# A change to a kernel

A Trainium2 kernel in raw Bass. Each change is traced through the code before it is run; then its result is given, and at the end why.

## The inputs

From the reference program:

~~~python
D_MODEL = 1024
BATCH = 1
SEQ = 1024
DEPTH = 2
EPS = 1e-5
ATTN_HEADS = 8
ATTN_KV_HEADS = 2
HEAD_DIM = 64
WINDOW = 128
ATTN_BLOCK = 128
ATTN_WIDTH = ATTN_HEADS * HEAD_DIM
KV_WIDTH = ATTN_KV_HEADS * HEAD_DIM
POOL_WINDOWS = (2, 4, 8, 16)
POOL_GROUPS = 4
POOL_WIDTH = D_MODEL // 2
POOL_GROUP_DIM = POOL_WIDTH // POOL_GROUPS
AP_IN = ATTN_WIDTH + 2 * KV_WIDTH + POOL_WIDTH
AP_OUT = ATTN_WIDTH + POOL_WIDTH
SSD_INNER = 2 * D_MODEL
SSD_HEAD_DIM = 64
SSD_HEADS = SSD_INNER // SSD_HEAD_DIM
SSD_GROUPS = 4
SSD_STATE = 128
SSD_CONV = 4
SSD_CHUNK = 128
SSD_CONV_DIM = SSD_INNER + 2 * SSD_GROUPS * SSD_STATE
SSD_IN = 2 * SSD_INNER + 2 * SSD_GROUPS * SSD_STATE + SSD_HEADS
FFN_HIDDEN = -(-8 * D_MODEL // (3 * 256)) * 256
N_EVEN = (DEPTH + 1) // 2
N_ODD = DEPTH // 2
kernel_name = "hybrid_swa_sink_pool_ssd_trunk"
_drawn_inputs = setup_inputs
def setup_inputs(seed: int = 0) -> dict:
    key = jax.random.key(seed)
    ks = jax.random.split(key, 24)
    f32 = jnp.float32
    def nrm(k, shape, scale):
        return jax.random.normal(k, shape, f32) * scale
    x = jax.random.normal(ks[0], (BATCH, SEQ, D_MODEL), f32)
    mix_norm_w = 1.0 + nrm(ks[1], (DEPTH, D_MODEL), 0.1)
    ap_w_in = nrm(ks[2], (N_EVEN, D_MODEL, AP_IN), D_MODEL ** -0.5)
    ap_sinks = nrm(ks[3], (N_EVEN, ATTN_HEADS), 0.5)
    pool_w = nrm(ks[4], (N_EVEN, POOL_GROUPS, POOL_GROUP_DIM, POOL_GROUP_DIM), POOL_GROUP_DIM ** -0.5)
    pool_scale = 1.0 + nrm(ks[5], (N_EVEN, POOL_WIDTH), 0.1)
    ap_w_out = nrm(ks[6], (N_EVEN, AP_OUT, D_MODEL), AP_OUT ** -0.5)
    ssd_w_in = nrm(ks[7], (N_ODD, D_MODEL, SSD_IN), D_MODEL ** -0.5)
    ssd_conv_w = nrm(ks[8], (N_ODD, SSD_CONV, SSD_CONV_DIM), SSD_CONV ** -0.5)
    ssd_conv_b = nrm(ks[9], (N_ODD, SSD_CONV_DIM), 0.02)
    dt0 = jnp.exp(jax.random.uniform(ks[10], (N_ODD, SSD_HEADS), f32, math.log(1e-3), math.log(1e-1)))
    ssd_dt_bias = dt0 + jnp.log(-jnp.expm1(-dt0))
    ssd_A_log = jnp.log(jax.random.uniform(ks[11], (N_ODD, SSD_HEADS), f32, 1.0, 16.0))
    ssd_D = 1.0 + nrm(ks[12], (N_ODD, SSD_HEADS), 0.1)
    ssd_norm_w = 1.0 + nrm(ks[13], (N_ODD, SSD_INNER), 0.1)
    ssd_w_out = nrm(ks[14], (N_ODD, SSD_INNER, D_MODEL), SSD_INNER ** -0.5)
    ffn_norm_w = 1.0 + nrm(ks[15], (DEPTH, D_MODEL), 0.1)
    w_gate = nrm(ks[16], (DEPTH, D_MODEL, FFN_HIDDEN), D_MODEL ** -0.5)
    w_up = nrm(ks[17], (DEPTH, D_MODEL, FFN_HIDDEN), D_MODEL ** -0.5)
    w_down = nrm(ks[18], (DEPTH, FFN_HIDDEN, D_MODEL), FFN_HIDDEN ** -0.5)
    final_norm_w = 1.0 + nrm(ks[19], (D_MODEL,), 0.1)
    return {"x": x, "mix_norm_w": mix_norm_w, "ap_w_in": ap_w_in, "ap_sinks": ap_sinks,
            "pool_w": pool_w, "pool_scale": pool_scale, "ap_w_out": ap_w_out,
            "ssd_w_in": ssd_w_in, "ssd_conv_w": ssd_conv_w, "ssd_conv_b": ssd_conv_b,
            "ssd_dt_bias": ssd_dt_bias, "ssd_A_log": ssd_A_log, "ssd_D": ssd_D,
            "ssd_norm_w": ssd_norm_w, "ssd_w_out": ssd_w_out, "ffn_norm_w": ffn_norm_w,
            "w_gate": w_gate, "w_up": w_up, "w_down": w_down, "final_norm_w": final_norm_w}
def setup_inputs(seed=0):
    import zlib
    import numpy as np
    out = dict(_drawn_inputs(seed))
    spreads = {}
    factors = {'ap_sinks': 8.0, 'ssd_conv_b': 2.99}
    for name, (base, spread) in spreads.items():
        noise = np.random.default_rng([zlib.crc32(name.encode()), seed]).standard_normal(out[name].shape)
        drawn = base * np.exp(spread * noise) if base else spread * noise
        out[name] = __import__('jax').numpy.asarray(drawn.astype(out[name].dtype))
    for name, factor in factors.items():
        out[name] = (out[name] * factor).astype(out[name].dtype)
    return out
~~~

## The kernel

This version passes the check below. Parts that the changes do not touch are left out, as marked.

~~~python
from contextlib import ExitStack
import concourse.bass as bass
from concourse import mybir
F32 = mybir.dt.float32
F32R = mybir.dt.float32r
ALU = mybir.AluOpType
ACT = mybir.ActivationFunctionType
AX_X = mybir.AxisListType.X
P = 128
EPS = 1e-5
NEG = -1e30
WINDOWS = (2, 4, 8, 16)
# ... lines 13 to 22 left out
    def count(self, name, more=0):
        v = self.n[name] + more
        return v if self.i is None or not self.per.get(name) else self.i * self.per[name] + v
    def add(self, name, k=1):
        self.n[name] += k
# ... lines 28 to 35 left out
class Order:
    def __init__(self, names):
        self.at = {name: i + 1 for i, name in enumerate(names)}
        assert len(self.at) == len(names)
        self.total, self.seen = len(names), 0
    def count(self, layer, *name):
        return layer * self.total + self.at[name]
    def step(self, layer, *name):
        self.seen += 1
        assert self.seen == self.count(layer, *name), (self.seen, layer, name)
LATE_SUM = {5: "T1", 6: "T2", 7: "T3", 4: "T4"}
FIRST_PAIR = ("M1g", "M2g", "M1u", "M2u", "M5g", "M6g", "M3g", "M7g", "M5u", "M6u", "M4g", "M3u", "M7u")
TILE_ORDER = (0, 1, 2, 4, 3, 5, 6, 7)
NEXT_PAIR = ("M2g", "M5g", "M6g", "M3g", "M7g", "M1u", "M4g", "M2u", "M5u", "M6u", "M3u", "M7u")
def trunk(nc, x, mix_norm_w, ap_w_in, ap_sinks, pool_w, pool_scale, ap_w_out, ssd_w_in, ssd_conv_w,
          ssd_conv_b, ssd_dt_bias, ssd_A_log, ssd_D, ssd_norm_w, ssd_w_out, ffn_norm_w, w_gate, w_up,
          w_down, final_norm_w, out):
    S, DM = x.shape[1], x.shape[2]
    NT = S // P
    NK = DM // P
# ... lines 56 to 62 left out
    SH = ssd_D.shape[1]
# ... lines 64 to 84 left out
    with ExitStack() as ctx:
        def sb(name, shape, dt=F32):
            return ctx.enter_context(nc.sbuf_tensor(name, shape, dt))
        def sem(name):
            return ctx.enter_context(nc.semaphore(name))
        xres = sb("xres", [P, NT, DM])
        xn_at = nc.sbuf_base
        xres_at = xn_at - 4 * NT * DM
        xn_hi = sb("xn_hi", [P, NK, S], F32R)
        xn_lo = sb("xn_lo", [P, NK, S], F32R)
# ... lines 95 to 100 left out
        ident = sb("ident", [P, P])
# ... lines 102 to 105 left out
        sink, dt_bias, exp_a, p_scale = small[:, 0:8], small[:, 8:40], small[:, 40:72], small[:, 72:76]
        ssq, std, rstd = small[:, 76:84], small[:, 84:92], small[:, 92:100]
        row_max, neg_max, row_sum, sink_exp = (
            [small[:, a + 4 * r:a + 4 * r + 4] for r in range(3)] for a in (100, 112, 124, 136))
# ... lines 110 to 117 stand in the diff
            n = 1
# ... lines 119 to 122 left out
        ps = ctx.enter_context(nc.psum_tensor("ps", [P, 8, BANK], F32))
        def pair(n):
            return ps[:, 2 * (n % 2):2 * (n % 2) + 2, :]
        def flat(ap):
            return ap.rearrange("p a b -> p (a b)")
        def f(ap):
            return ap.bitcast(F32)
# ... lines 130 to 167 left out
        H2 = NK // 2
        PRODUCT_UNIT = {1: 2, 2: 8, 5: 13, 6: 12, 3: 5, 7: 9, 4: 10}
        norm_wf, norm_wp = unit_at("norm_wf", 7, 0, [DM]), at("norm_wp", 4 * S, [DM])
        xs_n = [unit_at(f"xs_n{i}", 8 + i, 0, [DM]) for i in range(2)]
# ... lines 172 to 174 left out
        wdt = unit_at("wdt", 3, 0, [NK, SH])
        wdt_two = unit_at("wdt_two", 3, NK * SH, [NK, 2 * SH], F32R)
        wdt_hi, wdt_lo = wdt_two[:, :, 0:SH], wdt_two[:, :, SH:]
        ones = unit_at("ones", 3, 3 * NK * SH, [P], F32R)
        fold = unit_at("fold", 3, 3 * NK * SH + P, [SH])
        dtT = unit_at("dtT", 4, 0, [S])
        wv = {"g": unit_at("wv_g", 0, 0, [NK, 2 * P]), "u": unit_at("wv_u", 3, 0, [NK, 2 * P])}
# ... lines 182 to 221 left out
        parked_x = nc.dram_tensor("parked_x", (NT, P, DM), F32, kind="Internal").ap()
# ... lines 223 to 232 left out
        def pT_banks(j):
# ... lines 234 to 239 stand in the diff
            return t2_pairs[layer]["gu".index(m)][:, 0, :]
        def bank_b(layer, m):
            return t2_pairs[layer]["gu".index(m)][:, 1, :]
# ... lines 243 to 287 left out
            def count(self, more=0):
                return self.n + more if self.i is None else self.i * self.per + (self.n + more)
# ... lines 290 to 318 left out
        comb_hi_order = Order([("B11", 0), ("B21", 0), ("B11", 1), ("B21", 1), ("B11", 2), ("B21", 2), ("B12", 0), ("B22", 0),
# ... lines 320 to 322 left out
                               ("T3", 2), ("T3", 3), ("T4", 0), ("T4", 1), ("T4", 2), ("T4", 3)])
        comb_lo_order = Order([("B22", 0), ("T1", 0), ("T2", 0), ("B22", 1), ("T1", 1), ("B22", 2),
                               ("B22", 3), ("T1", 2), ("T1", 3), ("T2", 1), ("T2", 2), ("T2", 3),
# ... lines 326 to 331 stand in the diff
        def q_pair(p, m):
            return Q_BLOCKS[2 * p + "gu".index(m)]
        def q_blocks(g, n):
            return (bc_ + g, cc_ + g) if n == "bc" else tuple(xc + g * BG + 2 * int(n[1]) + i for i in range(2))
        def q_rows(g, n):
# ... lines 337 to 342 stand in the diff
            first = (2, 6)[i] if i < 2 else (2, 0, 6, 4)[(i - 2) % 4]
            return ps[:, first:first + 2, :]
# ... lines 345 to 362 left out
        q_copy_order = Order([(0, n) for n in ("M1g", "M1u", "M5g", "M6g", "M5u", "M6u")]
                             + [(p, n) for p in range(1, NQ - 1) for n in ("M1g", "M5g", "M6g", "M1u", "M5u", "M6u")]
                             + [(NQ - 1, n) for n in ("M1g", "M5g", "M6g")])
# ... lines 366 to 380 stand in the diff
        M1_TILES = (0, 1, 2, 7, 4, 5, 6, 3)
# ... lines 382 to 384 left out
        add_order = Order(adds)
# ... lines 386 to 402 left out
        def nt_banks(tt):
            return ps[:, 4:6, :] if tt % 2 else ps[:, 0:2, :]
        LAST = 3
        def down_count(layer, j, p, t_=3):
# ... lines 407 to 415 left out
        x_loaded = [sem(f"x_loaded{t}") for t in range(NT)]
        norm_w_loaded, const_loaded, wdt_loaded = sem("norm_w_loaded"), sem("const_loaded"), sem("wdt_loaded")
# ... lines 418 to 431 left out
        parked = [sem("parked0"), sem("parked1")]
# ... lines 433 to 443 left out
        down_full, down_added = sem("down_full"), sem("down_added")
        nt_full, nt_split = sem("nt_full"), sem("nt_split")
        wdt_hi_done, wdt_split = sem("wdt_hi_done"), sem("wdt_split")
        dts_v, dts_a = sem("dts_v"), sem("dts_a")
        gc_ready = sem("gc_ready")
        bc_loaded = [sem("bc_loaded0"), sem("bc_loaded1")]
        bc_hi_done, bc_lo_done, bc_full = sem("bc_hi_done"), sem("bc_lo_done"), sem("bc_full")
        q_loaded = {"g": sem("q_g_loaded"), "u": sem("q_u_loaded")}
        q_turn_full, q_val_ready = sem("q_turn_full"), sem("q_val_ready")
        q_turn_hi, q_turn_lo, q_pool_done = sem("q_turn_hi"), sem("q_turn_lo"), sem("q_pool_done")
        q_sum_ready, q_hi_done, q_lo_done = sem("q_sum_ready"), sem("q_hi_done"), sem("q_lo_done")
        q_full, q_copied, q_c_ready = sem("q_full"), sem("q_copied"), sem("q_c_ready")
        dt_rows_full, dtT_ready = sem("dt_rows_full"), sem("dtT_ready")
# ... lines 457 to 463 stand in the diff
        cb_freed, xdt_ready, m_ready = sem("cb_freed"), sem("xdt_ready"), sem("m_ready")
# ... lines 465 to 481 left out
        def _(sp):
# ... lines 483 to 527 left out
            def ffn(layer):
# ... lines 529 to 582 left out
                for s in range(5, SLICES):
                    load_slice(s // NP, s % NP)
                    if s in parts:
                        sp.wait_ge(h_ready, h_order.count(layer, NP - 1, "S3"))
# ... lines 587 to 597 stand in the diff
                        tt = back[s]
                        q = TILE_ORDER.index(tt)
# ... lines 600 to 602 left out
                        sp.dma_start(xres[:, tt, :], parked_x[tt]).then_inc(x_loaded[tt], 16)
            w_in = ssd_w_in[0]
            blocks = w_in[:, 0:(dtc // P) * P].rearrange("(k p) (j c) -> p k j c", p=P, c=P)
# ... lines 606 to 613 stand in the diff
                sp.dma_start(conv_rows[g * NCB + k], row_buffer(i)).then_inc(row_stored[i % 4], 16)
# ... lines 615 to 620 left out
            def q_stage():
# ... lines 622 to 631 left out
                for p in range(NQ - 1):
# ... lines 633 to 639 left out
                    else:
                        sp.dma_start(wdt[:, :, :], w_in[:, dtc:dtc + SH].rearrange("(k p) c -> p k c", p=P))\
                            .then_inc(wdt_loaded, 16)
                    store_row(row_at(p, "u", 1))
# ... lines 644 to 649 stand in the diff
# ... lines 650 to 658 left out
                if g == 0:
                    sp.wait_ge(q_lo_done, q_lo_order.count(0, NQ - 1, "M4g"))
# ... lines 661 to 686 left out
                for k in range(3, GP):
# ... lines 688 to 701 stand in the diff
# ... lines 702 to 704 left out
            for tt in range(4):
                sp.wait_ge(final_ready, tt + 1)
                sp.dma_start(out[0, tt * P:(tt + 1) * P, :], xres[:, tt, :]).then_inc(stored, 16)
            sp.wait_ge(final_ready, NT - 1)
            sp.dma_start(out[0, (NT - 2) * P:(NT - 1) * P, :], xres[:, NT - 2, :]).then_inc(stored, 16)
            sp.wait_ge(final_ready, NT)
            sp.dma_start(out[0, (NT - 1) * P:, BANK:], xres[:, NT - 1, BANK:]).then_inc(stored, 16)
        @block.gpsimd
        def _(pool):
# ... lines 714 to 834 left out
            def q_stage():
                def q_lo_of(p, mn):
                    m, n = mn[2], int(mn[1])
                    pool.wait_ge(q_hi_done, q_hi_order.count(0, p, mn))
                    v = wv[m]
                    src = {1: v[:, 0:H2, 0:P], 2: v[:, H2:, 0:P], 4: v[:, H2:, P:]}.get(n, q_val[n][:, :, :])
                    pool.tensor_tensor(q_lo[n][:, :, :], src, f(q_hi[n][:, :, :]), ALU.subtract).then_inc(q_lo_done, 1)
                    q_lo_order.step(0, p, mn)
                def q_sum(p, m, n):
# ... lines 844 to 850 stand in the diff
# ... lines 851 to 861 left out
                def turn_lo1(i):
                    cols = slice(i * P, (i + 1) * P)
                    pool.wait_ge(q_turn_hi, q_turn_hi_order.count(0, "T1", i))
                    pool.wait_ge(q_val_ready, q_val_order.count(0, "T2", i))
                    pool.tensor_tensor(t1_lo[:, :, cols], t1_new[:, :, cols], f(t1_hi[:, :, cols]), ALU.subtract)\
                        .then_inc(q_pool_done, 1)
                    q_pool_order.step(0, "T1", i)
                def turn_t4(i):
                    cols = slice(i * P, (i + 1) * P)
                    pool.wait_ge(q_val_ready, q_val_order.count(0, "T2", i))
# ... lines 872 to 874 left out
                def turn_lo3(i):
                    cols = slice(BANK + i * P, BANK + (i + 1) * P)
                    pool.wait_ge(q_turn_hi, q_turn_hi_order.count(0, "T3", i))
# ... lines 878 to 901 stand in the diff
                turn_t4(1)
                q_lo_of(0, "M1g")
# ... lines 904 to 912 left out
                for p in range(1, NQ):
                    last = p == NQ - 1
                    q_lo_of(p, "M1g")
# ... lines 916 to 928 stand in the diff
                        q_lo_of(p, "M2u")
# ... lines 930 to 933 left out
            def ssd_group(g, last=False):
                piece = in_group(g)
                if g == 0:
                    pool.wait_ge(q_c_ready, q_c_order.count(0, NQ - 2, "22u"))
# ... lines 938 to 983 left out
        def _(act):
# ... lines 985 to 1030 left out
            def table(function):
                act.activation(scratch, eps[:, :], function)
# ... lines 1033 to 1328 left out
            def tap0(i):
# ... lines 1330 to 1345 left out
            def row_silu(i):
                act.wait_ge(taps_done, i + 1)
                act.activation(row_buffer(i), row_buffer(i), ACT.Silu).then_inc(row_done, 1)
            def q_stage():
                def q_hi_of(p, mn):
                    m, n = mn[2], int(mn[1])
                    if m == "u":
                        act.wait_ge(q_full, q_order.count(0, p, f"M{n}g"))
                    elif p:
                        act.wait_ge(q_full, q_order.count(0, p - 1, f"M{n}u"))
# ... lines 1356 to 1362 stand in the diff
                        src = q_val[n][:, :, :]
                    act.activation(q_hi[n][:, :, :], src, ACT.Copy).then_inc(q_hi_done, 1)
                    q_hi_order.step(0, p, mn)
                def q_copy(p, mn):
# ... lines 1367 to 1370 left out
                        act.wait_ge(q_c_ready, q_c_order.count(0, p - 1, blk))
# ... lines 1372 to 1378 stand in the diff
                    turn_split(act.activation(xn_hi[:, 0:H2, cols], lo_k, ACT.Copy), "B12", i)
                    turn_split(act.activation(xn_hi[:, H2:, cols], hi_k, ACT.Copy), "B22", i)
                def turn_hi(n, i):
                    c1, c2 = slice(i * P, (i + 1) * P), slice(BANK + i * P, BANK + (i + 1) * P)
                    dst, src = {"T1": (t1_hi[:, :, c1], t1_new[:, :, c1]), "T2": (comb_hi[:, :, c1], comb_val[:, :, c1]),
                                "T3": (comb_hi[:, :, c2], comb_val[:, :, c2]), "T4": (t4_hi[:, :, c1], t4_val[:, :, c1])}[n]
                    if n == "T4":
                        act.wait_ge(q_pool_done, q_pool_order.count(0, "T4", i))
                    else:
                        act.wait_ge(q_val_ready, q_val_order.count(0, n, i))
                    turn_split(act.activation(dst, src, ACT.Copy), n, i)
# ... lines 1390 to 1407 stand in the diff
                table(ACT.Silu)
                q_hi_of(0, "M1g")
# ... lines 1410 to 1444 left out
                for p in range(1, NQ - 1):
# ... lines 1446 to 1469 left out
                    q_hi_of(p + 1, "M6g")
                    tap0(row_at(p, "u", 1))
                    q_hi_of(p + 1, "M3g")
                    q_hi_of(p + 1, "M7g")
                p = NQ - 1
                q_copy(p, "M1g")
                row_silu(row_at(p - 1, "u", 1))
                act.wait_ge(wdt_loaded, 16)
                act.activation(wdt_hi, wdt[:, :, :], ACT.Copy).then_inc(wdt_hi_done, 1)
                tap0(row_at(p - 1, "u", 2))
# ... lines 1480 to 1493 stand in the diff
                act.wait_ge(dts_v, 3)
                act.activation(gda_hi[:, :].rearrange("p (g c h) -> p g c h", g=G, h=HG),
                               D[6][:, :, :].rearrange("p c (g h) -> p g c h", h=HG), ACT.Copy).then_inc(dts_a, 1)
# ... lines 1497 to 1598 left out
        def _(pe):
# ... lines 1600 to 1617 left out
            def transposed(p, src):
                p = p.rearrange("p a (b c) -> p (a b) c", c=P)
                for k in range(NK):
                    ins = pe.transpose(p[:, k, :], src[:, k * P:(k + 1) * P], ident[:, :])
                t.add("tile")
                return ins
# ... lines 1624 to 1650 left out
            def plain_T(tt):
# ... lines 1652 to 1654 left out
                if tt == 0:
                    pe.wait_ge(down_added, add_order.count(0, "M7", 1, 0, 1))
                elif tt == 1:
                    pe.wait_ge(down_added, add_order.count(0, "M7", 3, 0, 1))
                transposed(nt_banks(tt), xs_n[tt % 2]).then_inc(nt_full, 1)
            def turn_T(i):
# ... lines 1661 to 1670 stand in the diff
                p_hi, p_lo = split_of(piece)
                tok = slice(half * BANK, (half + 1) * BANK)
# ... lines 1673 to 1676 left out
            def column_sums(dst, piece, half, part, blocks=range(NK)):
                w = split_of(piece)[part == 1]
                x_ = xn_lo if part == 2 else xn_hi
                tok = slice(half * BANK, (half + 1) * BANK)
# ... lines 1681 to 1696 left out
            def rows(bank, n, parts, first=True, last=True, ready=None):
                tok, col = slice(n // 2 * P, (n // 2 + 1) * P), slice(n % 2 * BANK, (n % 2 + 1) * BANK)
# ... lines 1699 to 1989 left out
            def bc_sums(i, half, part, blocks=range(NK)):
                dst = row_banks(i)[:, half, :]
                w, x_ = (bc_hi, bc_lo)[part == 1][i], (xn_hi, xn_lo)[part == 2]
                tok = slice(half * BANK, (half + 1) * BANK)
                for k in blocks:
                    ins = pe.matmul(dst, w[:, k, :], x_[:, k, tok], start=part == 0 and k == 0,
                                    stop=part == 2 and k == NK - 1, skip_group_check=True)
                return ins
            def q_product(p, mn):
                m, n = mn[2], int(mn[1])
                pe.wait_ge(q_hi_done, q_hi_order.count(0, p, mn))
# ... lines 2001 to 2007 stand in the diff
                    pe.wait_ge(taps_done, (row_at(p - 1, m, 1) if p else "gu".index(m)) + 1)
# ... lines 2009 to 2026 left out
                if (p, m) == (0, "g") and n in LATE_SUM:
# ... lines 2028 to 2033 left out
                    if n == 7:
                        pe.wait_ge(q_pool_done, q_pool_order.count(0, "T3", 0))
# ... lines 2036 to 2042 left out
            def dt_rows(half):
# ... lines 2044 to 2059 stand in the diff
                ins.then_inc(dt_full, 1)
# ... lines 2061 to 2070 left out
            def q_stage():
                pe.wait_ge(bc_lo_done, 2)
                pe.wait_ge(nt_split, NT // 2)
                pe.wait_ge(down_added, add_order.count(0, "M3", 0, 4, 1))
# ... lines 2075 to 2080 left out
                pe.wait_ge(down_added, add_order.count(0, "M3", 2, 4, 1))
                bc_sums(1, 0, 0)
                turn_T(2)
# ... lines 2084 to 2097 stand in the diff
                for p in range(1, NQ - 1):
                    q_product(p, "M1g")
# ... lines 2100 to 2112 left out
                p = NQ - 1
                q_product(p, "M1g")
# ... lines 2115 to 2127 stand in the diff
            def ssd_group(g, last=False):
# ... lines 2129 to 2140 left out
                def token_major(c):
                    tok = slice(c * P, (c + 1) * P)
# ... lines 2143 to 2152 left out
                    for b in range(BG):
# ... lines 2154 to 2160 stand in the diff
                    decay_sum_rows()
                    pe.wait_ge(taps_done, row_at(NQ - 1, "g", 1) + 1)
                    token_major(0)
                    pe.wait_ge(taps_done, row_at(NQ - 1, "g", 2) + 1)
# ... lines 2165 to 2174 left out
                for c in range(NT):
                    tok = slice(c * P, (c + 1) * P)
# ... lines 2177 to 2239 left out
        def _(dve):
# ... lines 2241 to 2314 left out
            def ffn(layer, outs):
# ... lines 2316 to 2337 left out
                    value(dve.tensor_tensor(t1_val[:, :, c2], lo_k, comb_val[:, :, c1], ALU.subtract), "T1", i)
# ... lines 2339 to 2342 left out
                    value(dve.tensor_tensor(comb_val[:, :, c1], hi_k, t1_val[:, :, c2], ALU.subtract), "T2", i)
                def tail_t3(i):
                    lo_k, hi_k, c1, c2 = views(i)
                    value(dve.tensor_tensor(comb_val[:, :, c2], hi_k, comb_val[:, :, c2], ALU.subtract), "T3", i)
# ... lines 2347 to 2349 left out
                    low(dve.tensor_tensor(xn_lo[:, H2:, c2], hi_k, f(xn_hi[:, H2:, c2]), ALU.subtract), "B22", i)
# ... lines 2351 to 2353 left out
                    value(dve.tensor_tensor(t4_val[:, :, c1], t4_val[:, :, c1], comb_val[:, :, c1], ALU.subtract), "T4", i)
# ... lines 2355 to 2372 left out
                    low(dve.tensor_tensor(t4_lo[:, :, c1], t4_val[:, :, c1], f(t4_hi[:, :, c1]), ALU.subtract), "T4", i)
# ... lines 2374 to 2471 left out
                def add_down(n, t_, first, half):
                    j, tt = DOWN.index(n), first + t_
# ... lines 2474 to 2480 stand in the diff
                    dve.tensor_tensor(dst, down_banks(layer, j)[t_], dst, ALU.add).then_inc(down_added, 1)
                    add_order.step(layer, n, t_, first, half)
                def final(tt):
                    if tt == NT - 1:
                        normed(4, tt, xres[:, tt, BANK:], norm_wp, cols=slice(BANK, DM)).then_inc(final_ready, 1)
                    else:
                        normed(4, tt, xres[:, tt, :], norm_wp).then_inc(final_ready, 1)
                def plain(tt):
                    if tt >= 6:
                        dve.wait_ge(q_turn_full, tt - 5)
# ... lines 2491 to 2493 left out
                def plain_lo(tt):
                    tok = slice(tt * P, (tt + 1) * P)
# ... lines 2496 to 2568 left out
            def q_stage(last_norm):
                def value(ins, *name):
                    ins.then_inc(q_val_ready, 1)
                    q_val_order.step(0, *name)
                def low(ins, *name):
# ... lines 2574 to 2580 stand in the diff
                    dve.wait_ge(q_turn_hi, q_turn_hi_order.count(0, "B22", i))
                    dve.wait_ge(x_parked[0], 16 * 4)
                    value(dve.tensor_tensor(t1_new[:, :, c1], lo_k, comb_val[:, :, c1], ALU.subtract), "T1", i)
                    dve.wait_ge(q_val_ready, q_val_order.count(0, "T1", i))
                    value(dve.tensor_tensor(comb_val[:, :, c1], hi_k, t1_new[:, :, c1], ALU.subtract), "T2", i)
                    value(dve.tensor_tensor(comb_val[:, :, c2], hi_k, comb_val[:, :, c2], ALU.subtract), "T3", i)
                def turn_rests(i):
                    lo_k, hi_k, c1, c2 = views(i)
                    dve.wait_ge(q_turn_hi, q_turn_hi_order.count(0, "B22", i))
                    low(dve.tensor_tensor(xn_lo[:, 0:H2, c2], lo_k, f(xn_hi[:, 0:H2, c2]), ALU.subtract), "B12", i)
                    low(dve.tensor_tensor(xn_lo[:, H2:, c2], hi_k, f(xn_hi[:, H2:, c2]), ALU.subtract), "B22", i)
# ... lines 2592 to 2600 left out
                def q_block(p, blk, m):
                    n, c = {"11": (2, 1), "12": (3, 6), "22": (7, 5)}[blk]
                    dve.wait_ge(q_copied, q_copy_order.count(0, p, f"M{c}{m}"))
                    dve.wait_ge(q_full, q_order.count(0, p, f"M{n}{m}"))
                    dst = q_bank(m, "22") if blk == "22" else q_bank(m, n)
                    dve.tensor_tensor(dst, q_bank(m, n), q_tmp[blk + m][:, :], ALU.add).then_inc(q_c_ready, 1)
                    q_c_order.step(0, p, blk + m)
                def taps(i):
                    g, k = ROWS[i]
                    full, row = flat(row_banks(i)), row_buffer(i)
                    dve.wait_ge(tap0_done, i + 1)
                    for shift in range(1, CONV):
                        tap = GC_TAP + k * CONV + CONV - 1 - shift
                        ins = dve.scalar_tensor_tensor(row[:, shift:], full[:, 0:S - shift], gconst[:, g, tap:tap + 1],
                                                       row[:, shift:], ALU.mult, ALU.add)
                        if shift < CONV - 1:
                            step(ins)
                        else:
                            ins.then_inc(taps_done, 1)
# ... lines 2620 to 2629 stand in the diff
                taps(1)
# ... lines 2631 to 2647 left out
                for p in range(1, NQ - 1):
# ... lines 2649 to 2657 left out
                    taps(row_at(p, "u", 1))
                p = NQ - 1
# ... lines 2660 to 2671 stand in the diff
                    return d[:, :, :].rearrange("p c (g h) -> p g c h", h=HG)
# ... lines 2673 to 2677 left out
                step(dve.tensor_tensor(dtv[:, :, :], ps[:, 4, 0:NT * SH].rearrange("p (c s) -> p c s", s=SH),
# ... lines 2679 to 2691 stand in the diff
                step(dve.tensor_tensor(lu[:, :, :], lu[:, :, :], eq[:, :, :], ALU.add))
# ... lines 2693 to 2696 left out
                dve.wait_ge(dts_a, 4)
# ... lines 2698 to 2704 left out
# ... lines 2705 to 2710 stand in the diff
# ... lines 2711 to 2822 left out
            def ssd_group(g, last=False):
# ... lines 2824 to 2904 left out
# ... lines 2905 to 2912 stand in the diff
# ... lines 2913 to 2952 left out
~~~

## The check

Each version is built for the chip and then run in the instruction-level simulator with its race detector on. The run must end, and the outputs must be finite and agree with the reference within bounds. A version can fail by a data race, a semaphore race, a deadlock, NaN or inf, wrong values, a read of memory that it has not written, or a refusal by the build. The simulator fills memory that was never written with NaN and refuses most reads of bytes that still belong to an earlier tile.

## Change 1, to the kernel above

~~~diff
--- before.py
+++ after.py
@@ -110,8 +110,10 @@
         rms = small[:, 148:156]
         inv_count, one_col, neg_sink = small[:, 156:172], small[:, 172:173], sb("neg_sink", [P, 8])
         scratch = small[:, 173:174]
+        if nc.sbuf_base % 64:
+            sb("shared_pad", [P, 8])
         shared_at = nc.sbuf_base
-        assert shared_at % 32 == 0
+        assert shared_at % 64 == 0
         SHARED = 12 * S
         sb("shared", [P, SHARED])
         def at(name, start, shape, dt=F32, origin=shared_at):
@@ -234,6 +236,8 @@
             return pair(j) if j >= 2 * NT - 2 else ps[:, 4:6, :]
         def turn_banks(layer, q):
             return t2_pairs[layer][q % 2] if q < 6 else ps[:, 2 * q - 8:2 * q - 6, :]
+        def turn_at(i):
+            return ps[:, 3:8:4, :] if i == 2 else nt_banks(4 + i % 3)
         def tail_banks(layer, i):
             return turn_banks(layer, TILE_ORDER.index(4 + i))
         def bank_a(layer, m):
@@ -326,6 +330,7 @@
                                ("T3", 1), ("T3", 2), ("T3", 3), ("T4", 0), ("T4", 1), ("T4", 2), ("T4", 3)])
         comb_pool_order = Order([("T3lo", 0)])
         NQ = 6
+        TURNS = (0, 2, 1, 3)
         Q_FIRST = FIRST_PAIR
         Q_BLOCKS = [(0, "x0"), (0, "x1")] + [(g, n) for g in range(1, G) for n in ("bc", "x0", "x1")]
         assert len(Q_BLOCKS) == 2 * NQ - 1
@@ -337,6 +342,8 @@
             return [(g, k) for k in ((0, 1) if n == "bc" else (2 + 2 * int(n[1]), 3 + 2 * int(n[1])))]
         ROWS = [(0, 0), (0, 1)] + [r for g, n in Q_BLOCKS for r in q_rows(g, n)]
         assert sorted(ROWS) == [(g, k) for g in range(G) for k in range(NCB)]
+        def q_load_count(p, m):
+            return sum(32 if q_pair(q, m)[1] == "bc" else 16 for q in range(p + 1))
         def row_at(p, m, blk):
             return 2 + 4 * p + 2 * "gu".index(m) + blk - 1
         def row_banks(i):
@@ -366,15 +373,17 @@
         q_c_order = Order([(0, n) for n in ("11g", "11u", "12g", "22g", "12u", "22u")]
                           + [(p, n) for p in range(1, NQ - 1) for n in ("11g", "12g", "22g", "11u", "12u", "22u")]
                           + [(NQ - 1, n) for n in ("11g", "12g", "22g")])
-        q_val_order = Order([(n, i) for i in range(4) for n in ("T1", "T2", "T3")])
+        q_val_order = Order([(n, i) for i in TURNS for n in ("T1", "T2", "T3")])
         q_turn_hi_order = Order([(n, i) for i in range(4) for n in ("B11", "B21")]
-                                + [(n, i) for i in range(4) for n in ("V12", "B12", "B22", "T1", "T2")]
+                                + [(n, i) for i in range(3) for n in ("V12", "B12", "B22")]
+                                + [(n, 0) for n in ("T1", "T2")] + [(n, 3) for n in ("V12", "B12", "B22")]
+                                + [(n, i) for i in TURNS[1:] for n in ("T1", "T2")]
                                 + [(n, i) for n in ("T3", "T4") for i in range(4)])
-        q_turn_lo_order = Order([(n, i) for i in range(4) for n in ("B12", "B22")]
+        q_turn_lo_order = Order([(n, i) for i in TURNS for n in ("B12", "B22")]
                                 + [("T2", i) for i in range(4)] + [("T3", i) for i in range(1, 4)]
                                 + [("T4", i) for i in range(4)])
-        q_pool_order = Order([("T1", i) for i in range(4)] + [("T4", i) for i in range(4)] + [("T3", 0)])
-        BC_SLICES = (40, 44)
+        q_pool_order = Order([("T1", i) for i in TURNS] + [("T4", i) for i in range(4)] + [("T3", 0)])
+        BC_SLICES = (17, 20)
         DOWN = ("M1", "M2", "M5", "M6", "M4", "M7", "M3")
         ADDS_TO = {"M1": ((4, 0), (4, 1), (0, 0), (0, 1)), "M2": ((4, 0),), "M5": ((4, 1), (0, 1)),
                    "M6": ((4, 1), (0, 0), (0, 1)), "M4": ((0, 0),), "M7": ((0, 0), (0, 1)), "M3": ((4, 1),)}
@@ -457,7 +466,7 @@
         tap0_done, taps_done, row_done = sem("tap0_done"), sem("taps_done"), sem("row_done")
         row_stored = [sem(f"row_stored{i}") for i in range(4)]
         rows_loaded = [sem("rows_loaded0"), sem("rows_loaded1")]
-        x_parked, x_back = [sem("x_parked0"), sem("x_parked1")], sem("x_back")
+        x_parked = [sem("x_parked0"), sem("x_parked1")]
         cb_full, xsT_full = sem("cb_full"), sem("xsT_full")
         sumT_ready, sums_stored = sem("sumT_ready"), sem("sums_stored")
         decay_loaded = [sem("decay_loaded0"), sem("decay_loaded1")]
@@ -587,11 +596,11 @@
                         for b in range(*parts[s]):
                             sp.dma_start(hidden[NP - 1][:, b * BANK:(b + 1) * BANK], h_set[:, b * BANK:(b + 1) * BANK])\
                                 .then_inc(h_stored, 16)
-                    if layer == 0 and s in (30, 31):
-                        i = s - 30
+                    if layer == 0 and s in (12, 13):
+                        i = s - 12
                         cols = ssd_w_in[0][:, (bc_, cc_)[i] * P:((bc_, cc_)[i] + 1) * P].rearrange("(k p) c -> p k c", p=P)
                         sp.dma_start(bc_raw[i][:, :, :], cols).then_inc(bc_loaded[i], 16)
-                    if layer == 0 and s == 55:
+                    if layer == 0 and s == 26:
                         sp.wait_ge(bc_lo_done, 2)
                         load_q(0, "g")
                     if s in back:
@@ -606,8 +615,13 @@
             rows = ssd_w_out[0].rearrange("(j p) n -> p j n", p=P)
             def load_q(p, m):
                 g, n = q_pair(p, m)
-                for h, b in enumerate(q_blocks(g, n)):
-                    sp.dma_start(wv[m][:, :, h * P:(h + 1) * P], blocks[:, :, b, :]).then_inc(q_loaded[m], 16)
+                first, second = q_blocks(g, n)
+                if second == first + 1:
+                    cols = w_in[:, first * P:(first + 2) * P].rearrange("(k p) c -> p k c", p=P)
+                    sp.dma_start(wv[m][:, :, :], cols).then_inc(q_loaded[m], 16)
+                else:
+                    sp.dma_start(wv[m][:, :, 0:P], blocks[:, :, first, :]).then_inc(q_loaded[m], 16)
+                    sp.dma_start(wv[m][:, :, P:], blocks[:, :, second, :]).then_inc(q_loaded[m], 16)
             def store_row(i):
                 g, k = ROWS[i]
                 sp.wait_ge(row_done, i + 1)
@@ -644,6 +658,9 @@
                     store_row(row_at(p, "u", 2))
             ffn(0)
             q_stage()
+            def load_back(*tiles):
+                for tt in tiles:
+                    sp.dma_start(xres[:, tt, :], parked_x[tt]).then_inc(x_loaded[tt], 16)
             def ssd_group(g):
                 piece = in_group(g)
                 def load_decay(c):
@@ -688,14 +705,21 @@
                     load_piece(k)
                     for c in DECAY_AFTER_PIECE.get(k, ()):
                         load_decay(c)
-                    if g == 0 and k == 5:
+                    if g == 0 and k == 3:
+                        sp.wait_ge(gc_ready, 1)
+                        load_back(0, 1)
+                    if g == 0 and k == 4:
                         store_row(row_at(NQ - 1, "g", 1))
                         store_row(row_at(NQ - 1, "g", 2))
-                        sp.wait_ge(gc_ready, 1)
+                        load_back(2)
+                    if g == 0 and k == 5:
+                        load_back(3)
+                    if g == 0 and k == 6:
                         for i in range(4):
                             sp.wait_ge(row_stored[i], 16 * ((len(ROWS) - 1 - i) // 4 + 1))
-                        for tt in range(NT):
-                            sp.dma_start(xres[:, tt, :], parked_x[tt]).then_inc(x_back, 16)
+                        load_back(4, 5)
+                if g == 0:
+                    load_back(6, 7)
                 t.add("chunk", NT)
                 t.add("out", 2 * NT)
             t = Tally(chunk=0, out=2 * NT)
@@ -844,7 +868,7 @@
                     v = wv[m]
                     a11, a12, a21, a22 = v[:, 0:H2, 0:P], v[:, H2:, 0:P], v[:, 0:H2, P:], v[:, H2:, P:]
                     if n == 5:
-                        pool.wait_ge(q_loaded[m], 32 * (p + 1))
+                        pool.wait_ge(q_loaded[m], q_load_count(p, m))
                     if m == "u":
                         pool.wait_ge(q_full, q_order.count(0, p, f"M{n}g"))
                     elif p:
@@ -878,24 +902,33 @@
                     pool.tensor_tensor(comb_lo[:, :, cols], comb_val[:, :, cols], f(comb_hi[:, :, cols]), ALU.subtract)\
                         .then_inc(q_pool_done, 1)
                     q_pool_order.step(0, "T3", i)
+                def step_weights():
+                    pool.wait_ge(wdt_hi_done, 1)
+                    pool.tensor_tensor(wdt_lo, wdt[:, :, :], f(wdt_hi), ALU.subtract).then_inc(wdt_split, 1)
+                    pool.memset(f(ones[:, :]), 1.0).then_inc(wdt_split, 1)
+                    pool.tensor_tensor(fold[0:2 * SH, :], ident[0:2 * SH, 0:SH], ident[0:2 * SH, SH:2 * SH], ALU.add)\
+                        .then_inc(wdt_split, 1)
                 def sums_and_lo(p, m):
                     q_sum(p, m, 5)
                     q_sum(p, m, 6)
                     q_lo_of(p, "M5" + m)
+                    if p == NQ - 1:
+                        step_weights()
                     q_sum(p, m, 3)
                     q_lo_of(p, "M6" + m)
                     q_lo_of(p, "M3" + m)
                     q_sum(p, m, 7)
                     q_lo_of(p, "M7" + m)
+                pool.wait_ge(q_turn_full, 3)
                 q_sum(0, "g", 5)
+                turn_lo1(0)
                 q_sum(0, "g", 6)
+                turn_lo1(2)
                 q_sum(0, "g", 3)
+                turn_lo1(1)
+                q_lo_of(0, "M5g")
+                q_lo_of(0, "M6g")
                 q_sum(0, "g", 7)
-                q_lo_of(0, "M5g")
-                turn_lo1(0)
-                q_lo_of(0, "M6g")
-                turn_lo1(1)
-                turn_lo1(2)
                 turn_lo1(3)
                 q_lo_of(0, "M3g")
                 turn_t4(0)
@@ -916,13 +949,7 @@
                     q_lo_of(p - 1, "M4u")
                     q_lo_of(p, "M2g")
                     sums_and_lo(p, "g")
-                    if last:
-                        pool.wait_ge(wdt_hi_done, 1)
-                        pool.memset(f(ones[:, :]), 1.0).then_inc(wdt_split, 1)
-                        pool.tensor_tensor(wdt_lo, wdt[:, :, :], f(wdt_hi), ALU.subtract).then_inc(wdt_split, 1)
-                        pool.tensor_tensor(fold[0:2 * SH, :], ident[0:2 * SH, 0:SH], ident[0:2 * SH, SH:2 * SH], ALU.add)\
-                            .then_inc(wdt_split, 1)
-                    else:
+                    if not last:
                         q_lo_of(p, "M1u")
                     q_lo_of(p, "M4g")
                     if not last:
@@ -1356,7 +1383,7 @@
                     elif n in (1, 2):
                         act.wait_ge(bc_full, 1)
                     if n in (1, 2, 4):
-                        act.wait_ge(q_loaded[m], 32 * (p + 1))
+                        act.wait_ge(q_loaded[m], q_load_count(p, m))
                         src = {1: wv[m][:, 0:H2, 0:P], 2: wv[m][:, H2:, 0:P], 4: wv[m][:, H2:, P:]}[n]
                     else:
                         act.wait_ge(q_sum_ready, q_sum_order.count(0, p, m, n))
@@ -1372,7 +1399,7 @@
                     act.activation(q_tmp[blk][:, :], q_bank(m, n), ACT.Copy).then_inc(q_copied, 1)
                     q_copy_order.step(0, p, mn)
                 def turn_first(i):
-                    lo_k, hi_k = (nt_banks(4 + i)[:, r, :].rearrange("p (k c) -> p k c", c=P) for r in range(2))
+                    lo_k, hi_k = (turn_at(i)[:, r, :].rearrange("p (k c) -> p k c", c=P) for r in range(2))
                     cols = slice(BANK + i * P, BANK + (i + 1) * P)
                     act.wait_ge(q_turn_full, i + 1)
                     turn_split(act.activation(comb_val[:, :, cols], lo_k, ACT.Copy), "V12", i)
@@ -1390,18 +1417,18 @@
                 for tt in range(4, NT):
                     last_square(0, tt)
                 turn_first(0)
+                turn_first(1)
+                turn_first(2)
                 act.wait_ge(x_parked[0], 16 * 4)
                 turn_hi("T1", 0)
                 turn_hi("T2", 0)
-                q_hi_of(0, "M5g")
-                turn_first(1)
+                turn_first(3)
+                turn_hi("T1", 2)
+                turn_hi("T2", 2)
                 turn_hi("T1", 1)
                 turn_hi("T2", 1)
+                q_hi_of(0, "M5g")
                 q_hi_of(0, "M6g")
-                turn_first(2)
-                turn_hi("T1", 2)
-                turn_hi("T2", 2)
-                turn_first(3)
                 turn_hi("T1", 3)
                 turn_hi("T2", 3)
                 q_hi_of(0, "M3g")
@@ -1480,14 +1507,13 @@
                 q_hi_of(p, "M4g")
                 q_copy(p, "M5g")
                 row_silu(row_at(p - 1, "u", 2))
+                act.activation(exp_a, exp_a, ACT.Exp).then_inc(dts_a, 1)
                 q_copy(p, "M6g")
                 act.wait_ge(q_full, q_order.count(0, p, "M2g"))
                 hi(Piece(SSD0))
-                table(ACT.Exp)
-                tap0(row_at(p, "g", 1))
                 act.wait_ge(dts_v, 1)
                 act.activation(D[2][:, :, :], D[1][:, :, :], ACT.Exp, scale=-1.0).then_inc(dts_a, 1)
-                act.activation(exp_a, exp_a, ACT.Exp).then_inc(dts_a, 1)
+                tap0(row_at(p, "g", 1))
                 act.wait_ge(dts_v, 2)
                 act.activation(D[4][:, :, :], D[3][:, :, :], ACT.Ln).then_inc(dts_a, 1)
                 hi(Piece(SSD0 + 1))
@@ -1661,10 +1687,16 @@
                 pe.wait_ge(xn_ready, t.count("tile", 1))
                 if i < 2:
                     pe.wait_ge(nt_split, i + 3)
+                elif i == 2:
+                    pe.wait_ge(down_added, add_order.count(0, "M3", 3, 4, 1))
                 else:
-                    pe.wait_ge(q_turn_lo, q_turn_lo_order.count(0, "B22", i - 2))
-                    pe.wait_ge(q_val_ready, q_val_order.count(0, "T3", i - 2))
-                transposed(nt_banks(4 + i), xs_n[i % 2]).then_inc(q_turn_full, 1)
+                    pe.wait_ge(q_turn_lo, q_turn_lo_order.count(0, "B22", 0))
+                    pe.wait_ge(q_val_ready, q_val_order.count(0, "T3", 0))
+                p = turn_at(i)
+                for k in range(NK):
+                    ins = pe.transpose(p[:, k // H2, k % H2 * P:(k % H2 + 1) * P], xs_n[i % 2][:, k * P:(k + 1) * P], ident[:, :])
+                t.add("tile")
+                ins.then_inc(q_turn_full, 1)
             def split_of(piece):
                 return [w[piece.slot][:, :].rearrange("p (k c) -> p k c", c=P) for w in (w_hi, w_lo)]
             def columns(dst, piece, half, blocks=range(NK)):
@@ -2001,7 +2033,7 @@
                 if n == 1 and p:
                     pe.wait_ge(taps_done, row_at(p - 1, m, 2) + 1)
                 elif n == 1:
-                    i = 2 + "gu".index(m)
+                    i = {"g": 3, "u": 1}[m]
                     pe.wait_ge(q_turn_lo, q_turn_lo_order.count(0, "B22", i))
                     pe.wait_ge(q_val_ready, q_val_order.count(0, "T3", i))
                 elif n == 2:
@@ -2044,16 +2076,17 @@
                 tok = slice(half * BANK, (half + 1) * BANK)
                 for k in range(NK):
                     if k:
-                        pe.matmul(ps[0:SH, 4 + half, :], wdt_hi[:, k, :], xn_lo[:, k, tok], start=False, stop=False,
+                        pe.matmul(ps[0:SH, 6 + half, :], wdt_hi[:, k, :], xn_lo[:, k, tok], start=False, stop=False,
                                   skip_group_check=True)
-                    ins = pe.matmul(ps[0:2 * SH, 4 + half, :], wdt_two[:, k, :], xn_hi[:, k, tok], start=k == 0,
+                    ins = pe.matmul(ps[0:2 * SH, 6 + half, :], wdt_two[:, k, :], xn_hi[:, k, tok], start=k == 0,
                                     stop=k == NK - 1, skip_group_check=True)
                     if k == 0:
-                        pe.matmul(ps[0:SH, 4 + half, :], wdt_hi[:, k, :], xn_lo[:, k, tok], start=False, stop=False,
+                        pe.matmul(ps[0:SH, 6 + half, :], wdt_hi[:, k, :], xn_lo[:, k, tok], start=False, stop=False,
                                   skip_group_check=True)
                 return ins
             def folds():
                 pe.wait_ge(dtT_ready, 1)
+                pe.wait_ge(taps_done, row_at(NQ - 2, "u", 2) + 1)
                 for tt in range(NT):
                     ins = pe.matmul(ps[:, 4, tt * SH:(tt + 1) * SH], dtT[0:2 * SH, tt * P:(tt + 1) * P], fold[0:2 * SH, :],
                                     start=True, stop=True)
@@ -2084,14 +2117,15 @@
                 bc_sums(1, 0, 1)
                 bc_sums(1, 0, 2)
                 turn_T(3)
-                pe.wait_ge(down_added, add_order.count(0, "M3", 3, 4, 1))
                 pe.wait_ge(q_turn_hi, q_turn_hi_order.count(0, "B22", 3))
+                pe.wait_ge(q_turn_lo, q_turn_lo_order.count(0, "B22", 2))
+                pe.wait_ge(q_val_ready, q_val_order.count(0, "T3", 2))
                 bc_sums(0, 1, 0)
                 bc_sums(0, 1, 1)
                 bc_sums(1, 1, 0)
-                bc_sums(1, 1, 1)
                 pe.wait_ge(q_turn_lo, q_turn_lo_order.count(0, "B22", 3))
                 bc_sums(0, 1, 2).then_inc(bc_full, 1)
+                bc_sums(1, 1, 1)
                 bc_sums(1, 1, 2).then_inc(bc_full, 1)
                 for mn in Q_FIRST:
                     q_product(0, mn)
@@ -2115,13 +2149,13 @@
                 q_product(p - 1, "M4u")
                 q_product(p, "M2g")
                 q_product(p, "M5g")
-                q_product(p, "M6g")
                 pe.wait_ge(wdt_split, 3)
-                pe.wait_ge(taps_done, row_at(p - 1, "u", 2) + 1)
+                pe.wait_ge(taps_done, row_at(p - 1, "u", 1) + 1)
                 dt_rows(0)
                 dt_rows(1).then_inc(dt_rows_full, 1)
+                q_product(p, "M6g")
+                folds()
                 q_product(p, "M3g")
-                folds()
                 q_product(p, "M7g")
             ffn(0)
             q_stage()
@@ -2154,7 +2188,6 @@
                         ins = pe.transpose(ps[:, XS, b * P:(b + 1) * P], yx[:, b, tok], ident[:, :])
                     ins.then_inc(xsT_full, 1)
                 if g == 0:
-                    pe.wait_ge(taps_done, row_at(NQ - 2, "u", 1) + 1)
                     z_half(0)
                     q_product(NQ - 1, "M4g")
                     z_half(1)
@@ -2474,7 +2507,7 @@
                     dst = xres[:, tt, half * BANK:(half + 1) * BANK]
                     dve.wait_ge(down_full, down_count(layer, j, NP - 1, t_))
                     if n == "M1":
-                        dve.wait_ge(x_loaded[tt], 16 * (layer + 2))
+                        dve.wait_ge(x_loaded[tt], 16 * (2 + 2 * layer))
                     else:
                         dve.wait_ge(down_added, max(add_order.count(layer, q, t_, first, half) for q in DOWN[:j]
                                                     if (first, half) in ADDS_TO[q]))
@@ -2574,7 +2607,7 @@
                     ins.then_inc(q_turn_lo, 1)
                     q_turn_lo_order.step(0, *name)
                 def views(i):
-                    lo_k, hi_k = (nt_banks(4 + i)[:, r, :].rearrange("p (k c) -> p k c", c=P) for r in range(2))
+                    lo_k, hi_k = (turn_at(i)[:, r, :].rearrange("p (k c) -> p k c", c=P) for r in range(2))
                     return lo_k, hi_k, slice(i * P, (i + 1) * P), slice(BANK + i * P, BANK + (i + 1) * P)
                 def turn_sums(i):
                     lo_k, hi_k, c1, c2 = views(i)
@@ -2620,10 +2653,10 @@
                 turn_sums(0)
                 turn_rests(0)
                 last_norm()
+                turn_sums(2)
+                turn_rests(2)
                 turn_sums(1)
                 turn_rests(1)
-                turn_rests(2)
-                turn_sums(2)
                 turn_rests(3)
                 turn_sums(3)
                 taps(0)
@@ -2660,12 +2693,11 @@
                 taps(row_at(p - 1, "u", 2))
                 q_block(p, "11", "g")
                 dve.wait_ge(dt_rows_full, 1)
-                dve.tensor_copy(dtT[0:2 * SH, :], flat(ps[:, 4:6, :])[0:2 * SH, :]).then_inc(dtT_ready, 1)
-                q_block(p, "12", "g")
-                step_sizes(lambda: q_block(p, "22", "g"), lambda: taps(row_at(p, "g", 1)))
-                taps(row_at(p, "g", 2))
+                dve.tensor_copy(dtT[0:2 * SH, :], flat(ps[:, 6:8, :])[0:2 * SH, :]).then_inc(dtT_ready, 1)
+                step_sizes(lambda: q_block(p, "12", "g"), lambda: q_block(p, "22", "g"), lambda: taps(row_at(p, "g", 1)),
+                           lambda: taps(row_at(p, "g", 2)))
             dtv, w1, eq, dA, dm, lu = D[0], D[3], D[5], D[6], D[6], D[7]
-            def step_sizes(block_22, first_taps):
+            def step_sizes(block_12, block_22, first_taps, last_taps):
                 def tiles(row):
                     return row.unsqueeze(1).to_broadcast([P, NT, SH])
                 def by_group(d):
@@ -2679,13 +2711,14 @@
                                        tiles(dt_bias), ALU.add))
                 dve.scalar_tensor_tensor(D[1][:, :, :], dtv[:, :, :], -1.0, dtv[:, :, :], ALU.mult, ALU.max)\
                     .then_inc(dts_v, 1)
-                block_22()
-                dve.wait_ge(dts_a, 1)
+                block_12()
+                dve.wait_ge(dts_a, 2)
                 dve.tensor_scalar(w1[:, :, :], D[2][:, :, :], 1.0, None, ALU.add).then_inc(dts_v, 1)
                 dve.wait_ge(dts_v, 2)
                 dve.scalar_tensor_tensor(eq[:, :, :], w1[:, :, :], 1.0, D[2][:, :, :], ALU.is_equal, ALU.mult)
                 step(dve.tensor_scalar(dm[:, :, :], w1[:, :, :], 1.0, 1e-30, ALU.subtract, ALU.max))
                 step(dve.reciprocal(dm[:, :, :], dm[:, :, :]))
+                block_22()
                 dve.wait_ge(dts_a, 3)
                 step(dve.tensor_tensor(lu[:, :, :], D[4][:, :, :], D[2][:, :, :], ALU.mult))
                 step(dve.tensor_tensor(lu[:, :, :], lu[:, :, :], dm[:, :, :], ALU.mult))
@@ -2705,6 +2738,7 @@
                 step(dve.tensor_copy(D[7][:, :, :].rearrange("p c s -> p (c s)"), ps[:, 5, 0:G * NT * HG]))
                 dve.tensor_tensor(flat_g(D[3][:, :, :].rearrange("p c s -> p (c s)")),
                                   flat_g(D[7][:, :, :].rearrange("p c s -> p (c s)")), acs, ALU.subtract).then_inc(dts_v, 1)
+                last_taps()
             dve.wait_ge(masks_ready, 12 + PAD)
             first_norm(2)
             dve.wait_ge(const_T, 1)
@@ -2905,8 +2939,8 @@
                 def outs(tt):
                     if tt == 0:
                         reciprocal_rms(0)
-                        if g == 0:
-                            dve.wait_ge(x_back, 16 * NT)
+                    if g == 0:
+                        dve.wait_ge(x_loaded[tt], 16 * 3)
                     add_out(rms, last)
                     add_out(rms, last)
                     if tt < 2:
~~~

### Trace

1. The diff, in order:
- `shared_at` padded to 64 bytes.
- `turn_at`: turn 2 in PSUM banks 3 and 7, turns 0 and 3 in 0:2, turn 1 in 4:6.
- `TURNS`, `q_load_count`, and the order tables for value, hi, lo and pool.
- `BC_SLICES` (17, 20); `bc_raw` loads at s 12 and 13; first `load_q` at s 26.
- `x_back` dropped; `x_loaded[tt]` carries the reload of `xres`, now staggered over k.
- `load_q`: one DMA when the two blocks are adjacent.
- Pool: the `wdt` split moves into `sums_and_lo` as `step_weights`; opening turns reordered.
- ACT: `turn_first` order, `exp_a` earlier, tail reordered.
- PE: `turn_T`, bank waits of M1, `dt_rows` in banks 6 and 7, `folds` gains a wait, tail order.
- DVE: waits of `x_loaded`, order of turns, `step_sizes` interleaving.

2. Order tables against issue. ACT issues first 0, 1, 2, then T1/T2 of 0, first 3, T1/T2 of 2, 1, 3. The new `q_turn_hi_order` lists V12/B12/B22 for 0 to 2, T1/T2 of 0, V12/B12/B22 of 3, T1/T2 of 2, 1, 3. DVE runs sums and rests 0, 2, 1, 3, which are `q_val_order` and `q_turn_lo_order`. Pool runs `turn_lo1` 0, 2, 1, 3. All agree.

3. Does turn 2 collide in banks 3 and 7? `row_banks(0)` is banks 2:4 and `row_banks(1)` is 6:8, so half 1 of each lies in 3 and 7. PE enters turn 2 after `down_added` of M3, 3, 4, 1. The half 1 `bc_sums` now wait for B22 lo of 2 and T3 of 2, which follow DVE's reads; ACT's reads come before, since DVE waits for B22 hi. Turn 3 reuses banks 0 and 1 after B22 lo 0 and T3 0. M1 waits `{"g": 3, "u": 1}`, which fits the last users of 0:2 and 4:6 if the M1 banks are unchanged. `q_bank` is left out.

4. `q_load_count`. Pairs g and u: `Q_BLOCKS[2p + index]`. For p = 0 both are x blocks, 16 each. A "bc" pair adds 32, by its two DMAs; an x pair has `second == first + 1`, one DMA, 16. The sums match at p = 0, a middle p and p = 5.

5. `x_loaded`: initial load 16, FFN 0 reload 32, SSD reload 48, FFN 1 reload 64. `16 * (2 + 2 * layer)` gives 32 and 64; `outs` waits 48. Consistent. Whether tiles 0 to 3 are free at `gc_ready` depends on overlay lines that are left out, so nothing rests on it.

6. BC loads: raw at s 12 and 13, split at 17 and 20, and SP waits `bc_lo_done` at s 26. SP has by then issued slices past 20, so no circle shows there. Unit lifetimes are left out.

7. Tail banks. `row_at(4, "u", 1)` = 20, banks (20-2)%4 = 2, so 6:8; row 21 gives 4:6. `dt_rows` into 6 and 7 waits for taps of row 20; `folds` in bank 4 waits for taps of row 21 and `dtT_ready`. The removed wait before `z_half(0)` is covered by the one before `dt_rows`.

8. `dts_a`: `exp_a` makes 1, D[2] makes 2, Ln makes 3, gda 4. DVE waits 2 before reading D[2], and 3 before D[4]. `block_12` precedes the `dts_a` 2 wait, and ACT's D[2] needs only `dts_v` 1, which comes before `block_12`. No circle here.

9. `step_weights` on Pool. It now runs in `sums_and_lo` for `p == NQ - 1`, so p = 5, m = "g", in this order: `q_sum(p, m, 5)`, `q_sum(p, m, 6)`, `q_lo_of(p, "M5" + m)`, `step_weights()`, `q_sum(p, m, 3)`, and later `q_sum(p, m, 7)`. Its first line is `pool.wait_ge(wdt_hi_done, 1)`. Who raises `wdt_hi_done`, and can that engine get there?

The increment is on ACT: `act.activation(wdt_hi, wdt[:, :, :], ACT.Copy).then_inc(wdt_hi_done, 1)`, issued after the loop `for p in range(1, NQ - 1)`, under `p = NQ - 1`. The diff does not move it.

10. What ACT must pass first. The loop body ends, unconditionally, with `q_hi_of(p + 1, "M6g")`, `tap0(row_at(p, "u", 1))`, `q_hi_of(p + 1, "M3g")`, `q_hi_of(p + 1, "M7g")`. On the last trip p = 4, these are for p = 5. In `q_hi_of`, n = 3 is not in (1, 2, 4), so it takes `act.wait_ge(q_sum_ready, q_sum_order.count(0, p, m, n))` with (5, "g", 3).

That count is reached only by Pool's `q_sum(5, "g", 3)`. For p = 1 to 4 Pool has no `step_weights` and the chain runs; at p = 5 Pool stops one instruction short of that sum.

11. Could another path break the circle? In the earlier code the wait on `wdt_hi_done` came after all four sums and their lows, so ACT could finish M3g and M7g first. Now ACT waits for `q_sum` 3 of pair 5, Pool waits for `wdt_hi_done`, and ACT raises that only after M3g, M7g, `q_copy(5, "M1g")` and `row_silu`. The Trainium skill's PSUM page states that the ScalarE and GpSimdE queues are strict FIFO, so ACT cannot bring the `wdt_hi` copy forward, nor Pool the sum. `wdt_loaded` from SP does not matter: the copy itself is never reached.

The semaphore is raised nowhere else in the printed lines, and both waits are on single instruction streams with no branch around them. So the circle closes on every schedule.

12. Weighing. The counts, the turn banks and the `dt_rows` banks close as far as printed. The uncertain points are the early `xres` reloads and early BC loads, whose overlays are left out. The `step_weights` circle is certain, and comes at pair 5 of the q stage, before the SSD group's reloads. The forecast is a hang: Pool on `wdt_hi_done`, ACT on `q_sum_ready`, and then PE, DVE and SP behind them.

Verdict before the run: it deadlocks (chance of passing: 3 in 100).

### Result

The version deadlocked.

~~~text
DeadlockException: Deadlock detected!
simulate(): machine quiescent with 12 timeline(s) still parked — deadlock:
  Core 0: PL waits for ACT, ACT waits for PL.
  Core 0: PL is stuck at I-2317 (TensorTensor, kernel.py:907): wdt_hi_done (Sem181) is 0 and must be >= 1. ACT I-5261 (Activation, kernel.py:1505) would add 1, but comes 6 instructions after I-5251, where ACT is stuck.
  Core 0: ACT is stuck at I-5251 (Activation, kernel.py:1391): q_sum_ready (Sem198) is 42 and must be >= 43. PL I-2322 (TensorTensor, kernel.py:884) would add 1, but comes 4 instructions after I-2317, where PL is stuck; 1 more instruction would add to it.
  Core 0: PE is stuck at I-13517 (EventSemaphore, just before kernel.py:2081): wdt_split (Sem182) is 0 and must be >= 3. PL I-2317 (TensorTensor, kernel.py:907) would add 1, but PL is stuck at it; 2 more instructions would add to it.
  Core
~~~

## Trying a fix

Steps 9 to 11 found this: PL stands at `wdt_hi_done` 0 of 1, ACT at `q_sum_ready` 42 of 43. Pool must issue both `q_sum(p, m, 3)` and `q_sum(p, m, 7)` before `step_weights()`, since ACT needs both sums first. The message is cut after PE.

~~~diff
--- before.py
+++ after.py
@@ -913,10 +913,10 @@
                     q_sum(p, m, 6)
                     q_lo_of(p, "M5" + m)
-                    if p == NQ - 1:
-                        step_weights()
                     q_sum(p, m, 3)
                     q_lo_of(p, "M6" + m)
                     q_lo_of(p, "M3" + m)
                     q_sum(p, m, 7)
+                    if p == NQ - 1:
+                        step_weights()
                     q_lo_of(p, "M7" + m)
                 pool.wait_ge(q_turn_full, 3)
~~~

Both sums now precede the wait, so ACT can pass M3g and M7g and reach `wdt_hi`. PE needs `wdt_split` 3 after M5g, whose low is already issued, and M7g comes only after that wait, so the later low of M7 closes no new circle. The order of sums and lows is unchanged. The remaining risk is a second fault in what the hang kept from running: the overlays under the moved tail and the early `xres` reloads. A pass is somewhat more likely than not. Chance of passing: 66 in 100.

The patched version passed the check.

The run confirms that the circle is gone and that nothing in the tail it had hidden fails; the patched version was not run on a chip. The patch cures the fault and adds no wait. It gives up the split's place between M5 and M3, but still issues it before the low of M7. Moving the `wdt_hi` copy ahead of `q_hi_of(p + 1, "M3g")` on ACT might also do; that was not run, and it rests on SP's lines before the `wdt` load, some of which are left out.

## Why change 1 failed

The deciding rule is in-order issue with a circular wait. The code gives the order, and the Trainium skill's PSUM page says that the ScalarE and GpSimdE queues are strict FIFO. Before the change, the call `sums_and_lo(p, "g")` had issued all that ACT's look-ahead needed before Pool met the wait. A chip would hang too.

The trace in hindsight. The forecast of the trace was right. Steps 9 to 11 decided it.

Step 10 errs in one phrase: "Pool stops one instruction short of that sum". The message puts I-2322 four instructions after the stuck I-2317; `step_weights` holds three of the instructions before that sum: the subtract that carries the wait and is the stuck I-2317, the memset and the add. None of its increments happens. The circle is the same at either distance.

Step 3 left `q_bank` open, step 5 the early `xres` reloads, and step 6 the unit lifetimes. The failing run stopped in the q stage and showed nothing on the reloads. The patched version keeps the printed lines of all three and passes, so the check does not object to them.

Step 12 names PE, DVE and SP as parked. The message confirms PE; the text breaks off before the others.

To carry over. When a wait moves earlier on one in-order queue, list what that queue issues after it, and check that the engine raising the awaited semaphore needs none of those increments first, directly or through another engine, above all in a last trip where the other engine's loop looks ahead with `p + 1`.
